# A change to a kernel

A Trainium2 kernel in Tile. Each change is traced through the code before it is run; then its result is given, and at the end why.

## The inputs

From the reference program:

~~~python
D_MODEL = 2048
BATCH = 1
SEQ = 512
DEPTH = 1
D_SSM = D_MODEL // 2
D_ATT = D_MODEL - D_SSM
SSM_HEADDIM = 64
SSM_HEADS = D_SSM // SSM_HEADDIM
SSM_GROUPS = 2
SSM_HPG = SSM_HEADS // SSM_GROUPS
SSM_STATE = 128
CONV_WIDTH = 4
CHUNK = 128
D_CONV = D_SSM + 2 * SSM_GROUPS * SSM_STATE
ATT_HEADDIM = 64
ATT_HEADS = D_ATT // ATT_HEADDIM
ATT_KV_HEADS = 2
ATT_QPK = ATT_HEADS // ATT_KV_HEADS
WINDOW = 128
D_KV = ATT_KV_HEADS * ATT_HEADDIM
PEER_HEADS = 8
PEER_KEYS = 128
PEER_EXPERTS = PEER_KEYS * PEER_KEYS
PEER_TOPK = 16
PEER_QDIM = 256
PEER_HALF = PEER_QDIM // 2
PEER_TOKEN_BLOCK = 128
N_MOD = 6
ALPHA = (2.0 * DEPTH) ** 0.25
BETA = (8.0 * DEPTH) ** -0.25
EPS = 1e-5
SPLIT_IDX = (D_SSM,
             D_SSM + D_CONV,
             D_SSM + D_CONV + SSM_HEADS,
             D_SSM + D_CONV + SSM_HEADS + D_ATT,
             D_SSM + D_CONV + SSM_HEADS + D_ATT + D_KV)
D_IN = SPLIT_IDX[-1] + D_KV
kernel_name = "hybrid_ssd_swa_peer_deepnorm_adaln"
~~~

The reference program's inputs, by name, type and shape:

~~~text
x: float32 [1, 512, 2048]
c: float32 [1, 2048]
w_ada: float32 [1, 2048, 12288]
b_ada: float32 [1, 12288]
w_in: float32 [1, 2048, 3856]
conv_w: float32 [1, 4, 1536]
conv_b: float32 [1, 1536]
dt_bias: float32 [1, 16]
a_log: float32 [1, 16]
d_skip: float32 [1, 16]
ssm_norm_g: float32 [1, 1024]
attn_sinks: float32 [1, 16]
attn_norm_g: float32 [1, 1024]
w_out: float32 [1, 2048, 2048]
ln1_g: float32 [1, 2048]
ln1_b: float32 [1, 2048]
peer_w_q: float32 [1, 2048, 2048]
peer_sub_keys: float32 [1, 8, 2, 128, 128]
peer_u: float32 [1, 16384, 2048]
peer_v: float32 [1, 16384, 2048]
ln2_g: float32 [1, 2048]
ln2_b: float32 [1, 2048]
~~~

## The kernel

This version passes the check below. Parts that the changes do not touch are left out, as marked.

~~~python
import math
from contextlib import ExitStack, nullcontext
import numpy as np
import concourse.bass as bass
import concourse.tile as tile
from concourse import mybir
from concourse.masks import make_identity
F32 = mybir.dt.float32
F32R = mybir.dt.float32r
F16 = mybir.dt.float16
I32 = mybir.dt.int32
U32 = mybir.dt.uint32
AF = mybir.ActivationFunctionType
ALU = mybir.AluOpType
AX = mybir.AxisListType
PSUM = bass.MemoryType.PSUM
P = 128
S = 512
D = 2048
NK = D // P
NB = S // P
H = 16
ALPHA = 2.0 ** 0.25
EPS = 1e-5
NEG = -1.0e30
LOW = -3.0e38
WAVE = ((0, 4), (4, 4), (8, 4), (12, 4))
SHARE = (4, 4, 8, 8)
RATE_X = 2
RATE_Z = 2.5
RATE_S = 0.6
EARLY_Q = 4
GATE2 = 5
TAIL = ((0, 1, 2, 3), (0, 2), (0,))
G_SCALE = 32768.0
GB = 1
T0 = GB * P
ND = NB - GB
NT = S - T0
U0 = 9
U1 = 112
C_C = 0
C_BADA = 16
C_CW = C_BADA + 64
C_CB = C_CW + 48
C_D = C_CB + 12
C_GS = C_D + 8
C_GA = C_GS + 8
C_L1G = C_GA + 8
C_L1B = C_L1G + 16
NCOL = C_L1B + 16
def make_plan():
    plan = [[] for _ in range(P)]
    def spread(kind, b, steps, t0, t1):
        done = 0
        for i in range(t0, t1):
            want = -(-steps * (i + 1 - t0) // (t1 - t0))
            plan[i].append((kind, b, want - done))
            done = want
# ... lines 60 to 69 left out
class Tags:
    def __init__(self, pool, default=2, **bufs):
        self.pool, self.default, self.bufs, self.alias = pool, default, bufs, {}
    def tile(self, shape, dt, name, tag):
        tag = self.alias.get(tag, tag)
        return self.pool.tile(shape, dt, name=name, tag=tag, bufs=self.bufs.get(tag, self.default))
class Ring:
    def __init__(self):
        self.slots, self.turn = {}, {}
    def add(self, pool, tag, *names):
        self.slots.setdefault(tag, []).extend((pool, n) for n in names)
    def tile(self, shape, dt, name, tag):
        n = self.turn.get(tag, 0)
        self.turn[tag] = n + 1
        pool, slot = self.slots[tag][n % len(self.slots[tag])]
        return pool.tile(shape, dt, name=name, tag=slot, bufs=1)
def body(ctx, tc, I, out, dbg=None):
    nc = tc.nc
    V, A, G, T = nc.vector, nc.scalar, nc.gpsimd, nc.tensor
    def dump(name, ap):
        if dbg is not None and name in dbg:
            nc.sync.dma_start(dbg[name], ap)
    ps = Ring()
    psp = ctx.enter_context(tc.tile_pool(name="psp", bufs=1, space=PSUM))
    ps.add(psp, "acc", "b0", "b1")
    ps.add(psp, "s", "b2", "b3")
    ps.add(psp, "po", "b4")
    ps.add(psp, "m", "b5", "b6")
    ps.add(psp, "pc", "b7")
    const = ctx.enter_context(tc.tile_pool(name="const", bufs=1))
    hp = ctx.enter_context(tc.tile_pool(name="hp", bufs=1))
    stp = ctx.enter_context(tc.tile_pool(name="stp", bufs=1))
    st = Ring()
# ... lines 103 to 106 left out
    cols = const.tile([P, NCOL], F32, name="cols")
    nc.sync.dma_start(cols, I["cols"])
    smallr = const.tile([P, 48], F32, name="smallr")
    nc.scalar.dma_start(smallr, I["small"].to_broadcast([P, 48]))
    ident = const.tile([P, P], F32, name="ident")
    make_identity(nc, ident)
    ones = const.tile([P, P], F32, name="ones")
    G.memset(ones, 1.0)
    triu = const.tile([P, P], F32, name="triu")
    G.affine_select(triu, ones, pattern=[[1, P]], compare_op=ALU.is_ge, fill=0.0, base=0, channel_multiplier=-1)
    iota = const.tile([P, P], F32, name="iota")
    G.iota(iota, pattern=[[1, P]], base=0, channel_multiplier=0, allow_small_or_imprecise_dtypes=True)
    iota16 = const.tile([P, P], F16, name="iota16")
    V.tensor_copy(iota16, iota)
    shift1 = const.tile([P, 16], F32, name="shift1")
    scale1 = const.tile([P, 16], F32, name="scale1")
    shift2 = const.tile([P, 16], F32, name="shift2")
    scale2 = const.tile([P, 16], F32, name="scale2")
    cs = const.tile([P, 16], F32, name="cs")
    g1s = tc.dram_tile([1, D], F32, name="g1s")
    g2s = tc.dram_tile([1, D], F32, name="g2s")
    xns = tc.dram_tile([NB, P, D], F32, name="xns")
    resid = tc.dram_tile([NB, P, D], F32, name="resid")
    gas = tc.dram_tile([P, P, NT], F32, name="gas")
    gds = tc.dram_tile([NT // 32, 32, P, 4, 32], F32, name="gds")
    ct_ = const.tile([P, 16], F32, name="ct_")
    ch = const.tile([P, 16], F32, name="ch")
# ... lines 134 to 136 left out
    def split(st, raw, shape, tag, gain=None):
        hi = st.tile(shape, F32R, name="hi", tag=tag + "hi")
        lo = st.tile(shape, F32R, name="lo", tag=tag + "lo")
        return hi, lo, split_into(hi, lo, raw, gain)
    def split_into(hi, lo, raw, gain=None):
        if gain is None:
            A.copy(hi, raw)
            return V.tensor_tensor(lo, raw, hi.bitcast(F32), ALU.subtract)
        else:
            A.activation(hi, raw, AF.Copy, scale=gain)
            return V.scalar_tensor_tensor(lo, raw, gain, hi.bitcast(F32), ALU.mult, ALU.subtract)
    def mm3(ps, lh, ll, rh, rl, start, stop):
        T.matmul(ps, lh, rh, start=start, stop=False)
        T.matmul(ps, lh, rl, start=False, stop=False)
        return T.matmul(ps, ll, rh, start=False, stop=stop)
    def rsq(pool, v, n, scale, tag):
        b = pool.tile([P, n], F32, name="rb", tag=tag + "b")
        t = pool.tile([P, n], F32, name="rt", tag=tag + "t")
        w = pool.tile([P, n], F32, name="rw", tag=tag + "w")
        V.tensor_scalar(b, v, scale, EPS, ALU.mult, ALU.add)
        A.sqrt(w, b)
        V.reciprocal(t, w)
        V.tensor_tensor(w, t, t, ALU.mult)
        V.tensor_tensor(w, w, b, ALU.mult)
        V.tensor_scalar(w, w, -0.5, 1.5, ALU.mult, ALU.add)
        V.tensor_tensor(t, t, w, ALU.mult)
        return t
    def ada(st, ps, ac, m, slot, dst, plus=None, pieces=((0, 1024), (1024, 1024))):
        for c0, w in pieces:
            n = 1024 // w
            acc = ac.tile([P, w], F32, name="acc", tag="ada")
            for k0 in range(0, 16, n):
                raw = st.tile([P, n, w], F32, name="wa", tag="raw" if (w == 512 and k0 // n % 2) else "rawa")
                nc.sync.dma_start(raw, I["w_ada"][k0 * P:(k0 + n) * P, m * D + c0:m * D + c0 + w].rearrange(
                    "(k p) c -> p k c", p=P))
                for kt in range(k0, k0 + n):
                    with tc.issue_after(pace[0]):
                        if kt == 0:
                            V.tensor_scalar(acc, raw[:, 0, :], cs[:, 0:1], None, ALU.mult)
                        else:
                            V.scalar_tensor_tensor(acc, raw[:, kt - k0, :], cs[:, kt:kt + 1], acc, ALU.mult, ALU.add)
                yield
            if plus is not None:
                pc = ps.tile([P, 512], F32, name="pc", tag="pc")
                for j in range(w // P):
                    T.matmul(pc[:, j:j + 1], acc[:, j * P:(j + 1) * P], ones[:, 0:1], start=True, stop=True)
                d0, dn = c0 // P, w // P
                V.scalar_tensor_tensor(dst[:, d0:d0 + dn], pc[:, :dn], plus,
                                       cols[:, C_BADA + slot * 16 + d0:C_BADA + slot * 16 + d0 + dn], ALU.add, ALU.add)
                continue
            for j in range(w // 512):
                osl = slice(c0 + j * 512, c0 + (j + 1) * 512)
                row = ac.tile([1, 512], F32, name="grow", tag="pre")
                nc.scalar.dma_start(row, I["bg"][slot:slot + 1, osl])
                pc = ps.tile([P, 512], F32, name="pc", tag="pc")
                T.matmul(pc[0:1, :], ones[:, 0:1], acc[:, j * 512:(j + 1) * 512], start=True, stop=True)
                V.tensor_tensor(row, pc[0:1, :], row, ALU.add)
                nc.scalar.dma_start(dst[:, osl], row)
    def run(gen):
        for _ in gen:
            pass
    pace = [None]
    def pump(gen, n):
        for _ in range(n):
            if next(gen, gen) is gen:
                return
    with ExitStack() as sa:
        mx = sa.enter_context(tc.tile_pool(name="mx", bufs=1))
        rt = Tags(sa.enter_context(tc.tile_pool(name="rt", bufs=2)), bT=1, cT=1, xdt=1, btok=1, cbm=1, hst=1, sc=1, sq=1, ada=1)
        win = I["w_in"]
        hhi = hp.tile([P, NK, S], F32R, name="hhi", tag="ahi")
        hlo = hp.tile([P, NK, S], F32R, name="hlo", tag="alo")
        turn = [0]
        def early(m, slot, dst, plus, d0, n):
            w, c0, step = n * P, d0 * P, 16 // n
            mv = SHARE[d0 // 4]
            acc = rt.tile([P, w], F32, name="acc", tag="ada")
            pc = ps.tile([P, 512], F32, name="pc", tag="pc")
            for k0 in range(0, NK, step):
                pool, tag = ((rt, "xdt"), (rt, "sc"), (mx, "ya0"), (mx, "ya1"))[turn[0] % 4]
                turn[0] += 1
                raw = pool.tile([P, step, w], F32, name="wa", tag=tag)
                nc.sync.dma_start(raw, I["w_ada"][k0 * P:(k0 + step) * P, m * D + c0:m * D + c0 + w].rearrange(
                    "(k p) c -> p k c", p=P))
                for k in range(step):
                    kk = k0 + k
                    if kk % mv == mv - 1:
                        T.matmul(pc[0:1, :w], cs[:, kk:kk + 1], raw[:, k, :], start=kk == mv - 1, stop=kk == NK - 1)
                    elif kk == 0:
                        V.tensor_scalar(acc, raw[:, 0, :], cs[:, 0:1], None, ALU.mult)
                    else:
                        V.scalar_tensor_tensor(acc, raw[:, k, :], cs[:, kk:kk + 1], acc, ALU.mult, ALU.add)
                yield
            row = rt.tile([1, w], F32, name="erow", tag="pre")
            A.copy(row, pc[0:1, :w])
            for j in range(n):
                T.matmul(pc[:, j:j + 1], acc[:, j * P:(j + 1) * P], ones[:, 0:1], start=True, stop=False)
                T.matmul(pc[:, j:j + 1], row[:, j * P:(j + 1) * P], ones[0:1, 0:1], start=False, stop=True)
            V.scalar_tensor_tensor(dst[:, d0:d0 + n], pc[:, :n], plus,
                                   cols[:, C_BADA + slot * 16 + d0:C_BADA + slot * 16 + d0 + n], ALU.add, ALU.add)
        def ada1(d0, n):
            yield from early(1, 1, scale1, 1.0, d0, n)
            yield from early(0, 0, shift1, 0.0, d0, n)
        def modulate(d0, n):
            for k in range(d0, d0 + n):
                xr = rt.tile([P, S], F32, name="xr", tag="t0")
                nc.scalar.dma_start(xr, I["xT"][:, k, :])
                A.activation(xr, xr, AF.Identity, scale=scale1[:, k:k + 1], bias=shift1[:, k:k + 1])
                split_into(hhi[:, k, :], hlo[:, k, :], xr)
        def partgemm(src, ps_tile, k0, n, tag="raw"):
            raw = st.tile([P, n, P], F32, name="wi", tag=tag)
            nc.sync.dma_start(raw, src[:, k0:k0 + n, :])
            hi, lo, ins = split(st, raw, [P, n, P], "w")
            pace[0] = ins.ins
            for k in range(n):
                kk = k0 + k
                mm3(ps_tile, hi[:, k, :], lo[:, k, :], hhi[:, kk, :], hlo[:, kk, :], kk == 0, kk == NK - 1)
        def colgemm(src, ps_tile, rate):
            for half in range(2):
                partgemm(src, ps_tile, half * 8, 8)
                due[0] += rate
                pump(rest, int(due[0]))
                due[0] -= int(due[0])
        def modrest():
            yield from ada(st, ps, rt, 2, 0, g1s)
            yield from ada(st, ps, rt, 4, 3, scale2, 1.0)
            yield from ada(st, ps, rt, 3, 2, shift2, 0.0, ((0, 1024),))
        rest = modrest()
        due = [0.0]
        yssd = mx.tile([P, 8, S], F32, name="yssd")
        hcw = mx.tile([P, 60], F32, name="hcw")
        V.tensor_scalar(hcw, cols[:, C_CW:C_CW + 60], 0.5, None, ALU.mult)
        def conv_silu(ci, pst, dst):
            pre = rt.tile([P, S + 3], F32, name="pre", tag="pre")
            G.memset(pre[:, 0:3], 0.0)
            A.copy(pre[:, 3:], pst)
            u = rt.tile([P, S], F32, name="cu", tag="t0")
            A.activation(u, pst, AF.Identity, scale=hcw[:, ci * 4 + 3:ci * 4 + 4], bias=hcw[:, 48 + ci:49 + ci])
            for w in range(3):
                V.scalar_tensor_tensor(u, pre[:, w:w + S], hcw[:, ci * 4 + w:ci * 4 + w + 1], u, ALU.mult, ALU.add)
            th = rt.tile([P, S], F32, name="th", tag="t1")
            A.activation(th, u, AF.Tanh)
            V.scalar_tensor_tensor(dst, th, 1.0, u, ALU.add, ALU.mult)
        gt_ = {}
        def group_tiles(g):
            gt_["bT"] = rt.tile([P, S], F32, name="bT", tag="bT")
            gt_["cT"] = rt.tile([P, S], F32, name="cT", tag="cT")
            return [gt_["bT"], gt_["cT"]] + [yssd[:, g * 4 + j, :] for j in range(4)]
        dsts = group_tiles(0)
        kT = mx.tile([P, P + S], F32, name="kT")
        G.memset(kT[:, :P], 0.0)
        pieces = WAVE
        run(ada1(*pieces[0]))
        modulate(*pieces[0])
        wave = [ps.tile([P, 512], F32, name=f"pw{i}", tag=("acc", "acc", "s", "s", "po", "m", "m")[i]) for i in range(7)]
        for q, (d0, n) in enumerate(pieces):
            end = q + 1 == len(pieces)
            ahead = iter(()) if end else ada1(*pieces[q + 1])
            for i in range(7):
                partgemm(win[i if i < 6 else 12], wave[i], d0, n, ("raw", "rawa")[i % 2])
                pump(ahead, 1)
                if end and i < 6:
                    conv_silu(i, wave[i], dsts[i])
                elif end:
                    A.copy(kT[:, P:], wave[i])
            if not end:
                run(ahead)
                modulate(*pieces[q + 1])
        vtok = mx.tile([P, NB, P], F32, name="vtok")
        dt = mx.tile([P, NB, H], F32, name="dt")
        pv = [ps.tile([P, 512], F32, name=f"pv{b}", tag="ssmm"[b]) for b in range(NB)]
        for qd in range(4):
            raw = st.tile([P, 4, 256], F32, name="wv", tag="raw")
            nc.sync.dma_start(raw, I["w_vdt"][:, qd * 4:qd * 4 + 4, :])
            hi, lo, ins = split(st, raw, [P, 4, 256], "w")
            for b in range(NB):
                for k in range(4):
                    kk = qd * 4 + k
                    sl = slice(b * P, (b + 1) * P)
                    mm3(pv[b][:, :256], hhi[:, kk, sl], hlo[:, kk, sl], hi[:, k, :], lo[:, k, :], kk == 0, kk == NK - 1)
        for b in range(NB):
            A.copy(vtok[:, b, :], pv[b][:, :P])
            V.tensor_tensor(dt[:, b, :], pv[b][:, P:P + H], smallr[:, 0:H], ALU.add)
        sp = [mx.tile([P, NB, H], F32, name=f"sp{i}") for i in range(4)]
# ... lines 321 to 334 left out
        an = mx.tile([P, H], F32, name="an")
        A.activation(an, smallr[:, H:2 * H], AF.Exp)
        da = mx.tile([P, NB, H], F32, name="da")
        V.scalar_tensor_tensor(da, dt, -1.0, an[:, None, :].to_broadcast([P, NB, H]), ALU.mult, ALU.mult)
        acol = mx.tile([P, NB, H], F32, name="acol")
        dte = mx.tile([P, NB, H], F32, name="dte")
        cd = mx.tile([P, NB, H], F32, name="cd")
        daf = da.rearrange("p c h -> p (c h)")
        pc = ps.tile([P, 512], F32, name="pc", tag="m")
        T.matmul(pc[:, 0:64], triu, daf, start=True, stop=True)
        T.matmul(pc[:, 64:128], ones, daf, start=True, stop=True)
        V.tensor_copy(acol.rearrange("p c h -> p (c h)"), pc[:, 0:64])
        V.tensor_copy(cd.rearrange("p c h -> p (c h)"), pc[:, 64:128])
        V.tensor_tensor(dte, cd, acol, ALU.subtract)
        A.activation(dte, dte, AF.Exp)
        A.activation(cd, cd, AF.Exp)
        pr = ps.tile([P, 512], F32, name="pr", tag="m")
        for b in range(NB):
            T.matmul(pr[:H, b * P:(b + 1) * P], da[:, b, :], triu, start=True, stop=True)
        asplit = mx.tile([P, S], F32R, name="asplit")
        pick = mx.tile([P, H], F32R, name="pick")
# ... lines 356 to 360 left out
        def ssd_tokens(i):
            g = ssd["g"]
            src = ssd["bT"] if i == 0 else yssd[:, g * 4 + i - 2, :]
            pt = ps.tile([P, 512], F32, name="pt", tag="m")
            for b in range(NB):
                T.transpose(pt[:, b * P:(b + 1) * P], src[:, b * P:(b + 1) * P], ident)
            if i == 0:
                btok, cbm = ssd["btok"], ssd["cbm"]
                V.tensor_copy(btok.rearrange("p c n -> p (c n)"), pt)
                pcb = ps.tile([P, 512], F32, name="pcb", tag="m")
                for b in range(NB):
                    sl = slice(b * P, (b + 1) * P)
                    T.matmul(pcb[:, sl], ssd["bT"][:, sl], ssd["cT"][:, sl], start=True, stop=True)
                V.tensor_tensor(cbm, pcb.rearrange("p (c l) -> p c l", l=P),
                                triu[:, None, :].to_broadcast([P, NB, P]), ALU.mult)
            else:
                hh = g * 8 + (i - 2) * 2
                V.tensor_tensor(
# ... lines 379 to 381 left out
        def ssd_begin(g, bT, cT):
            ssd.update(g=g, bT=bT, cT=cT)
            ssd["xdt"] = rt.tile([P, NB, S], F32, name="xdt", tag="xdt")
            ssd["btok"] = rt.tile([P, NB, P], F32, name="btok", tag="btok")
            ssd["cbm"] = rt.tile([P, NB, P], F32, name="cbm", tag="cbm")
            ssd["hst"] = rt.tile([P, 3, S], F32, name="hst", tag="hst")
        def ssd_states():
            g, xdt, hst = ssd["g"], ssd["xdt"], ssd["hst"]
            for b in range(NB - 1):
                xd = rt.tile([P, S], F32, name="xd", tag="t0")
                V.tensor_tensor(xd.rearrange("p (r q) -> p r q", q=64), xdt[:, b, :].rearrange("p (r q) -> p r q", q=64),
                                dte[:, b, g * 8:g * 8 + 8].unsqueeze(2).to_broadcast([P, 8, 64]), ALU.mult)
                pst = ps.tile([P, 512], F32, name="pst", tag="m")
                T.matmul(pst, ssd["btok"][:, b, :], xd, start=True, stop=True)
                if b == 0:
                    V.tensor_copy(hst[:, 0, :], pst)
                else:
                    hm = rt.tile([P, S], F32, name="hm", tag="t1")
# ... lines 400 to 403 left out
        def ssd_heads(j):
            g, xdt, hst, cbm, cT = ssd["g"], ssd["xdt"], ssd["hst"], ssd["cbm"], ssd["cT"]
            py = ps.tile([P, 512], F32, name="py", tag="po")
            for r in range(2):
                h = g * 8 + j * 2 + r
                pa = ps.tile([P, 512], F32, name="par", tag="s")
                T.matmul(pa, pick[:48, h:h + 1].to_broadcast([48, P]), asplit[:48, :], start=True, stop=True)
                e = rt.tile([P, S], F32, name="e", tag="e")
                for b in range(NB):
                    sl = slice(b * P, (b + 1) * P)
                    A.activation(e[:, sl], pa[:, sl], AF.Relu, scale=-1.0, bias=acol[:, b, h:h + 1])
                A.activation(e, e, AF.Exp, scale=-1.0)
                ct = rt.tile([P, 3 * P], F32, name="ct", tag="ct")
                A.activation(ct, pa[:, P:], AF.Exp)
                V.tensor_tensor(e, e, cbm.rearrange("p c l -> p (c l)"), ALU.mult)
                V.tensor_tensor(ct, ct, cT[:, P:], ALU.mult)
                hs = slice((j * 2 + r) * 64, (j * 2 + r + 1) * 64)
                for b in range(NB):
                    sl = slice(b * P, (b + 1) * P)
                    T.matmul(py[r * 64:(r + 1) * 64, sl], xdt[:, b, hs], e[:, sl], start=True, stop=b == 0)
                    if b > 0:
                        T.matmul(py[r * 64:(r + 1) * 64, sl], hst[:, b - 1, hs], ct[:, (b - 1) * P:b * P], start=False, stop=True)
            yv = yssd[:, g * 4 + j, :]
            V.scalar_tensor_tensor(yv, yv, cols[:, C_D + g * 4 + j:C_D + g * 4 + j + 1], py, ALU.mult, ALU.add)
# ... lines 428 to 431 left out
        for n, i in enumerate((2, 3, 4, 5, 0, 1)):
            if n == 4:
                dsts = group_tiles(1)
            pa = ps.tile([P, 512], F32, name="pa", tag="acc")
            colgemm(win[6 + i], pa, RATE_X)
            conv_silu(6 + i, pa, dsts[i] if i < 2 else yssd[:, 2 + i, :])
            if n < 4:
                ssd_heads(n)
        ya = [mx.tile([P, 4, S], F32, name=f"ya{i}", tag=f"ya{i}") for i in range(2)]
        yatt = [ya[i // 4][:, i % 4, :] for i in range(8)]
        mask = mx.tile([P, 2, 256], F32, name="mask")
        mk1 = mask[:, 1, :]
        G.memset(mk1, 0.0)
        G.affine_select(mk1, mk1, pattern=[[-1, 256]], compare_op=ALU.is_ge, fill=NEG, base=P, channel_multiplier=1)
        G.affine_select(mk1, mk1, pattern=[[1, 256]], compare_op=ALU.is_ge, fill=NEG, base=-1, channel_multiplier=-1)
        G.affine_select(mask[:, 0, :], mk1, pattern=[[1, 256]], compare_op=ALU.is_ge, fill=NEG, base=-P, channel_multiplier=0)
        rsum = mx.tile([P, 8], F32, name="rsum")
        G.memset(rsum, 0.0)
        def square_sum(c, y):
            sq = rt.tile([P, S], F32, name="sq", tag="sq")
            A.activation(sq, y, AF.Square)
            pc = ps.tile([P, 512], F32, name="pq", tag="m")
            for b in range(NB):
                T.matmul(pc[:, b:b + 1], sq[:, b * P:(b + 1) * P], ones[:, 0:1], start=True, stop=True)
            V.tensor_tensor(rsum[:, c:c + NB], rsum[:, c:c + NB], pc[:, 0:NB], ALU.add)
        probs = {}
        def scores(i):
            pa = ps.tile([P, 512], F32, name="pa", tag="acc")
            colgemm(win[13 + i], pa, RATE_Z)
            q = rt.tile([P, S], F32, name="q", tag="t1")
            A.copy(q, pa)
            sc = rt.tile([P, NB, 2, 256], F32, name="sc", tag="xdt" if i % 2 else "sc")
            for b0 in (0, 2):
                pS = [ps.tile([P, 512], F32, name=f"pS{r}", tag="s") for r in range(2)]
                for b in (b0, b0 + 1):
                    for r in range(2):
                        rs = slice(r * 64, (r + 1) * 64)
                        T.matmul(pS[r][:, (b - b0) * 256:(b - b0 + 1) * 256], q[rs, b * P:(b + 1) * P],
                                 kT[rs, b * P:b * P + 256], start=True, stop=True)
                mk = mask if b0 == 0 else mask[:, 1:2, :].to_broadcast([P, 2, 256])
                for r in range(2):
                    V.scalar_tensor_tensor(sc[:, b0:b0 + 2, r, :], pS[r].rearrange("p (b k) -> p b k", b=2), 0.125,
                                           mk, ALU.mult, ALU.add)
            mm = rt.tile([P, NB, 2], F32, name="mm", tag="mm")
# ... lines 476 to 478 left out
            es = rt.tile([P, NB, 2], F32, name="es", tag="es")
# ... lines 480 to 482 left out
            sm = rt.tile([P, NB, 2], F32, name="sm", tag="sm")
# ... lines 484 to 490 left out
        def values(i):
            sc, sm = probs.pop(i)
            po = ps.tile([P, 512], F32, name="po", tag="po")
            for b in range(NB):
                pp = ps.tile([P, 512], F32, name="pp", tag="m")
                for r in range(2):
                    V.tensor_scalar(sc[:, b, r, :], sc[:, b, r, :], sm[:, b, r:r + 1], None, ALU.mult)
                    for kb in range(2):
                        if b == 0 and kb == 0:
                            continue
                        T.transpose(pp[:, (r * 2 + kb) * P:(r * 2 + kb + 1) * P], sc[:, b, r, kb * P:(kb + 1) * P], ident)
                pT = rt.tile([P, 4, P], F32, name="pT", tag="e")
                if b == 0:
                    A.copy(pT[:, 1, :], pp[:, P:2 * P])
                    A.copy(pT[:, 3, :], pp[:, 3 * P:4 * P])
                else:
                    A.copy(pT.rearrange("p a l -> p (a l)"), pp)
                for r in range(2):
                    od = po[r * 64:(r + 1) * 64, b * P:(b + 1) * P]
                    vs = slice(r * 64, (r + 1) * 64)
                    if b > 0:
                        T.matmul(od, vtok[:, b - 1, vs], pT[:, r * 2, :], start=True, stop=False)
                    T.matmul(od, vtok[:, b, vs], pT[:, r * 2 + 1, :], start=b == 0, stop=True)
            V.tensor_copy(yatt[i], po)
            square_sum(4, yatt[i])
        def gate(i):
            pa = ps.tile([P, 512], F32, name="pa", tag="acc")
            colgemm(win[21 + i], pa, RATE_Z)
            zh = rt.tile([P, S], F32, name="zh", tag="t0")
            th = rt.tile([P, S], F32, name="zt", tag="t1")
            A.activation(zh, pa, AF.Copy, scale=0.5)
            A.activation(th, pa, AF.Tanh, scale=0.5)
            V.scalar_tensor_tensor(th, th, 1.0, zh, ALU.add, ALU.mult)
            V.tensor_tensor(yssd[:, i, :], yssd[:, i, :], th, ALU.mult)
            square_sum(0, yssd[:, i, :])
        ssd_begin(1, dsts[0], dsts[1])
        for i in (0, 2, 3, 4, 5):
            ssd_tokens(i)
        ssd_states()
        scores(0)
        ssd_heads(0)
# ... lines 532 to 534 left out
        ssd_heads(3)
        for i in range(1, 8):
            scores(i)
            values(i - 1)
            if i != 4:
                gate(i if i < 4 else i - 1)
        values(7)
        gate(7)
        run(rest)
        rms = const.tile([P, 8], F32, name="rms")
        V.tensor_copy(rms, rsq(rt, rsum, 8, 1.0 / 1024, "q"))
        for i in range(8):
            split_into(hhi[:, i, :], hlo[:, i, :], yatt[i], cols[:, C_GA + i:C_GA + i + 1])
        for i in range(8):
            split_into(hhi[:, 8 + i, :], hlo[:, 8 + i, :], yssd[:, i, :], cols[:, C_GS + i:C_GS + i + 1])
    st.slots["raw"] += st.slots["rawa"]
    keep = ctx.enter_context(tc.tile_pool(name="keep", bufs=1))
    h2t = keep.tile([P, D], F32, name="h2t")
    gacc = keep.tile([P, D], F32, name="gacc")
    exi = keep.tile([P, P], I32, name="exi")
    adot = keep.tile([P, P], F32, name="adot")
    gw0 = keep.tile([P, P], F32, name="gw0")
    ps.slots["acc"] = [(psp, f"b{n}") for n in range(6)]
    ps.slots["m"] = ps.slots["pc"] = [(psp, "b6"), (psp, "b7")]
    h2hi, h2lo = hhi, hlo
    def colgemm2(src, ps_tile, c0, c1=S):
        for half in range(2):
            raw = st.tile([P, 8, P], F32, name="wu", tag="raw")
            nc.sync.dma_start(raw, src[:, half * 8:half * 8 + 8, :])
            hi, lo, ins = split(st, raw, [P, 8, P], "w")
            pace[0] = ins.ins
            for k in range(8):
                kk = half * 8 + k
                mm3(ps_tile, hi[:, k, :], lo[:, k, :], h2hi[:, kk, c0:c1], h2lo[:, kk, c0:c1], kk == 0, kk == NK - 1)
        return hi, lo, ins
    with ExitStack() as sb:
        xb = sb.enter_context(tc.tile_pool(name="xb", bufs=1))
        rt = Tags(sb.enter_context(tc.tile_pool(name="rtB", bufs=2)), t1=5, ada=1)
        g1 = xb.tile([P, D], F32, name="g1")
        xres = xb.tile([P, NB, D], F32, name="xres")
        stats = xb.tile([P, NB, 4, 6], F32, name="stats")
        mv = xb.tile([P, NB, 2], F32, name="mv")
        st.slots["rawa"] = [(xb, "ra0"), (xb, "ra1")]
        gc = xb.tile([P, 16], F32, name="gc")
        bc = xb.tile([P, 16], F32, name="bc")
        shifting = ada(st, ps, rt, 3, 2, shift2, 0.0, ((1024, 1024),))
        def queries(hc):
            pa = ps.tile([P, 512], F32, name="pq", tag="acc")
            colgemm2(I["w_q"][hc], pa[:, :2 * P], 0, 2 * P)
            A.copy(gacc[:, hc * S:hc * S + 2 * P], pa[:, :2 * P])
        def norm1(b):
            V.bn_aggr(mv[:, b, :], stats[:, b, :, :])
            rs = rsq(rt, mv[:, b, 1:2], 1, 1.0, "l")
            sl = slice(b * P, (b + 1) * P)
            for q in range(4):
                xq = xres[:, b, q * 512:(q + 1) * 512]
                V.tensor_scalar(xq, xq, mv[:, b, 0:1], rs[:, 0:1], ALU.subtract, ALU.mult)
                pt = ps.tile([P, 512], F32, name="pt", tag="m")
                for k in range(4):
                    T.transpose(pt[:, k * P:(k + 1) * P], xres[:, b, (q * 4 + k) * P:(q * 4 + k + 1) * P], ident)
                hT = rt.tile([P, 4, P], F32, name="hT", tag="hT")
                for k in range(4):
                    kk = q * 4 + k
                    if k < 3:
                        A.activation(hT[:, k, :], pt[:, k * P:(k + 1) * P], AF.Identity,
                                     scale=gc[:, kk:kk + 1], bias=bc[:, kk:kk + 1])
                    else:
                        V.tensor_scalar(hT[:, k, :], pt[:, k * P:(k + 1) * P], gc[:, kk:kk + 1], bc[:, kk:kk + 1],
                                        ALU.mult, ALU.add)
# ... lines 604 to 606 left out
                if b < GB:
                    pb = ps.tile([P, 512], F32, name="pb", tag="m")
# ... lines 609 to 612 left out
        for tbs, dc in [(t, d) for t in ((0, 1), (2, 3)) for d in range(4)]:
            dsl = slice(dc * 512, (dc + 1) * 512)
            t1 = {}
            for half in (1, 0):
                pa = {b: ps.tile([P, 512], F32, name=f"po{b}", tag="acc") for b in tbs}
                for q in range(4):
                    raw = st.tile([P, 2, 512], F32, name="wo", tag="raw")
                    nc.sync.dma_start(raw, I["w_out"][dc, half * 2 + q // 2][:, q % 2 * 2:q % 2 * 2 + 2, :])
                    hi, lo, ins = split(st, raw, [P, 2, 512], "w")
                    pace[0] = ins.ins
                    for b in tbs:
                        sl = slice(b * P, (b + 1) * P)
                        for k in range(2):
                            kk = (1 - half) * 8 + q * 2 + k
                            mm3(pa[b], hhi[:, kk, sl], hlo[:, kk, sl], hi[:, k, :], lo[:, k, :],
                                q == 0 and k == 0, q == 3 and k == 1)
                    if dc or tbs[0]:
                        due[0] += RATE_S
                        pump(shifting, int(due[0]))
                        due[0] -= int(due[0])
                if tbs[0] and dc == 3 and half == 0:
                    for hc in range(EARLY_Q):
                        queries(hc)
                if half == 1:
                    if tbs[0] == 0:
                        nc.scalar.dma_start(g1[:, dsl], g1s[0:1, dsl].to_broadcast([P, 512]))
                    for b in tbs:
                        nc.scalar.dma_start(xres[:, b, dsl], I["x"][b * P:(b + 1) * P, dsl])
                for b in tbs:
                    if half == 1:
                        t1[b] = rt.tile([P, 512], F32, name="t1", tag="t1")
# ... lines 644 to 651 left out
            if tbs[0] and dc == 0:
                run(shifting)
                V.tensor_tensor(gc, cols[:, C_L1G:C_L1G + 16], scale2, ALU.mult)
                V.tensor_tensor(bc, cols[:, C_L1B:C_L1B + 16], scale2, ALU.mult)
# ... lines 656 to 659 left out
    yg = Tags(ctx.enter_context(tc.tile_pool(name="yg", bufs=1)), row=3, gl=2)
    pending, count = [], [0]
    def consume(after):
        n, row = pending.pop(0)
        e = n % P
        if n == P:
            A.activation(adot, adot, AF.Gelu)
            V.tensor_tensor(adot, adot, gw0, ALU.mult)
        with tc.issue_after(after):
            if n < P:
                V.scalar_tensor_tensor(gacc, row, 1.0, h2t, ALU.mult, ALU.mult, accum_out=adot[:, e:e + 1])
            elif e == 0:
                V.tensor_scalar(gacc, row, adot[:, 0:1], None, ALU.mult)
            else:
                V.scalar_tensor_tensor(gacc, row, adot[:, e:e + 1], gacc, ALU.mult, ALU.add)
    def fetch(pace, after, lag):
        while len(pending) > lag:
            consume(after)
        if count[0] == 2 * P:
            while pending:
                consume(after)
            return
        n = count[0]
        count[0] += 1
        row = yg.tile([P, D], F32, name="row", tag="row")
        G.tensor_copy(row[:, 0:1], pace)
        G.indirect_dma_start(out=row, out_offset=None, in_=I["u" if n < P else "v"],
                             in_offset=bass.IndirectOffsetOnAxis(ap=exi[:, n % P:n % P + 1], axis=0))
        pending.append((n, row))
    stq = ctx.enter_context(tc.tile_pool(name="stq", bufs=1))
    st.add(stq, "raw", "r4", "r5")
    st.slots["rawa"] = st.slots["raw"]
    st.add(stq, "whi", "h2")
    st.add(stq, "wlo", "l2")
    with ExitStack() as sc_:
        sel = sc_.enter_context(tc.tile_pool(name="sel", bufs=1))
        rt = Tags(sc_.enter_context(tc.tile_pool(name="rtC", bufs=2)), best=1, pos=1, gsm=1, pf=1, gq=1, oj=4,
                  qT=3, gb=1, tr0=1, tr1=1, tr2=1, gf0=1, gf1=1, gf2=1)
        rt.alias = {"ada": "gq", "pre": "qT", "oi": "qT", "keyT": "oj", "o1": "oj", "pu": "oj"}
        vals = sel.tile([P, NB, 16, 16], F32, name="vals")
        idx = sel.tile([P, NB, 16, 16], F32, name="idx")
        gate2 = ada(st, ps, rt, 5, 1, g2s)
        def top16(dv, di, src, n):
            s2 = rt.tile([P, 256], F32, name="s2", tag="s2")
            V.max(dv[:, 0:8], src)
            V.max_index(di[:, 0:8], dv[:, 0:8], src)
            V.match_replace(out=s2[:, :n], in_to_replace=dv[:, 0:8], in_values=src, imm_value=LOW)
            V.max(dv[:, 8:16], s2[:, :n])
            V.max_index(di[:, 8:16], dv[:, 8:16], s2[:, :n])
        lrow = []
        for n in range(2):
            r = yg.tile([P, D], F32, name="lrow", tag="row")
            nc.scalar.dma_start(r, I["rows"][n:n + 1, :].to_broadcast([P, D]))
            lrow.append(r)
        for b in range(NB):
            xr = yg.tile([P, D], F32, name="xr", tag="row")
            nc.scalar.dma_start(xr, xns[b])
            G.tensor_tensor(xr, xr, lrow[0], ALU.mult)
            G.tensor_tensor(xr, xr, lrow[1], ALU.add)
            nc.scalar.dma_start(resid[b], xr)
        for hc in range(16):
            pa = ps.tile([P, 512], F32, name="pa", tag="acc")
            c0 = 2 * P if hc < EARLY_Q else 0
            colgemm2(I["w_q"][hc], pa[:, c0:], c0)
            if hc >= GATE2:
                pump(gate2, 3)
            keyT = rt.tile([P, P], F32, name="keyT", tag="keyT")
            nc.scalar.dma_start(keyT, I["keysT"][:, hc, :])
            qT = gacc[:, hc * S:hc * S + S] if hc < EARLY_Q else rt.tile([P, S], F32, name="qT", tag="qT")
            A.copy(qT[:, c0:], pa[:, c0:])
            pS = ps.tile([P, 512], F32, name="pS", tag="m")
            iu = rt.tile([P, NB, 16], U32, name="iu", tag="iu")
            for b in range(NB):
                T.matmul(pS[:, b * P:(b + 1) * P], qT[:, b * P:(b + 1) * P], keyT, start=True, stop=True)
            for b in range(NB):
                top16(vals[:, b, hc, :], iu[:, b, :], pS[:, b * P:(b + 1) * P], P)
            V.tensor_copy(idx[:, :, hc, :], iu)
        dump("vals", vals)
        dump("idx", idx)
        run(gate2)
        gw = sel.tile([P, NB, P], F32, name="gw")
        isel = sel.tile([P, NB, P], F32, name="isel")
        jsel = sel.tile([P, NB, P], F32, name="jsel")
        def second_topk(b):
            vv = vals[:, b, :, :].rearrange("p (h c) k -> p h c k", c=2)
            ii = idx[:, b, :, :].rearrange("p (h c) k -> p h c k", c=2)
            best = rt.tile([P, 8, 16], F32, name="best", tag="best")
            pos = rt.tile([P, 8, 16], U32, name="pos", tag="pos")
            for h in range(8):
                cand = rt.tile([P, 16, 16], F32, name="cand", tag="cand")
                V.tensor_tensor(cand, vv[:, h, 0, :].unsqueeze(2).to_broadcast([P, 16, 16]),
                                vv[:, h, 1, :][:, None, :].to_broadcast([P, 16, 16]), ALU.add)
                top16(best[:, h, :], pos[:, h, :], cand.rearrange("p a b -> p (a b)"), 256)
                yield
            pu = rt.tile([P, 8, 16], U32, name="pu", tag="pu")
            pf = rt.tile([P, 8, 16], F32, name="pf", tag="pf")
            for which, (dst, op, arg) in enumerate(((isel, ALU.logical_shift_right, 4), (jsel, ALU.bitwise_and, 15))):
                V.tensor_scalar(pu, pos, arg, None, op)
                V.tensor_copy(pf, pu)
                for h in range(8):
                    eq = rt.tile([P, 16, 16], F32, name="eq", tag="cand")
# ... lines 761 to 764 left out
                    if h % 2:
                        yield
            if b < GB:
                V.scalar_tensor_tensor(exi, isel[:, b, :], 128.0, jsel[:, b, :], ALU.mult, ALU.add)
            gb = (gw0 if b < GB else gw[:, b, :]).rearrange("p (h k) -> p h k", k=16)
            V.tensor_tensor(gb, best, best[:, :, 0:1].to_broadcast([P, 8, 16]), ALU.subtract)
            A.activation(gb, gb, AF.Exp)
            sm = rt.tile([P, 8], F32, name="gsm", tag="gsm")
            V.tensor_reduce(sm, gb, AX.X, ALU.add)
            V.reciprocal(sm, sm)
            V.tensor_tensor(gb, gb, sm.unsqueeze(2).to_broadcast([P, 8, 16]), ALU.mult)
            yield
        def build_g(b):
            tr = []
            for n, src in enumerate((isel, jsel, gw)):
                pt = ps.tile([P, 512], F32, name="ptg", tag="m")
                T.transpose(pt[:, :P], src[:, b, :], ident)
                t = rt.tile([P, P], F32, name=f"tr{n}", tag=f"tr{n}")
# ... lines 783 to 787 left out
            g16 = rt.tile([P, P], F16, name="g16", tag="gb")
            ghi = rt.tile([P, P], F32, name="ghi", tag="gf0")
# ... lines 790 to 794 left out
            def onehots(k):
                oj = rt.tile([P, 2, P], F16, name="oj", tag="oj")
                oi = rt.tile([P, 2, 2, P], F16, name="oi", tag="oi")
                for tt in range(2):
                    t = k * 2 + tt
                    A.activation(oj[:, tt, :], iota16, AF.Abs, bias=jT[:, t:t + 1])
                    for n in range(2):
                        V.tensor_scalar(oi[:, tt, n, :], iota16, iT[:, t:t + 1], parts[n][:, t:t + 1], ALU.is_equal, ALU.mult)
                A.activation(oj, oj, AF.Relu, scale=-1.0, bias=ones[:, 0:1])
                return oj, oi
            def gather(k, oj, oi, pg):
                for tt in range(2):
                    for n in range(2):
                        T.matmul(pg[:, (k % 2 * 2 + tt) * P:(k % 2 * 2 + tt + 1) * P], oj[:, tt, :], oi[:, tt, n, :],
                                 start=n == 0, stop=n == 1)
            def keep_g(k, pg):
                t4 = k // 2
                if t4 % 8 == 0:
                    gq[0] = rt.tile([P, P, 32], F32, name="gq", tag="gq")
                A.activation(gq[0][:, :, t4 % 8 * 4:t4 % 8 * 4 + 4], pg.rearrange("p (t i) -> p i t", t=4), AF.Copy,
                             scale=1.0 / G_SCALE)
                if t4 % 8 == 7:
                    nc.scalar.dma_start(gds[(b - GB) * 4 + t4 // 8].rearrange("g j i t -> j g (i t)"),
                                        gq[0].rearrange("p (g i) t -> p g (i t)", i=4))
            hot, pgs = {}, {}
            for k in range(64 + 2):
                if k < 64:
                    hot[k] = onehots(k)
                if 0 <= k - 1 < 64:
                    if (k - 1) % 2 == 0:
                        pg = ps.tile([P, 512], F32, name="pg", tag="m")
                    gather(k - 1, *hot.pop(k - 1), pg)
                    pgs[k - 1] = pg
                if k >= 2 and (k - 2) % 2 == 1:
                    keep_g(k - 2, pgs.pop(k - 2))
                yield
        def dense_u(i):
            pa = ps.tile([P, 512], F32, name="pa", tag="acc")
            hl = colgemm2(I["uT"][i], pa[:, :NT], T0)
            gl = yg.tile([P, NT], F32, name="gl", tag="gl")
            A.activation(gl, pa[:, :NT], AF.Gelu)
            nc.scalar.dma_start(gas[i], gl)
            return hl
        choose = [second_topk(b) for b in range(NB)]
        build = [build_g(b) for b in range(GB, NB)]
        plan = make_plan()
        for i in range(U1):
            hl = dense_u(i)
            for kind, b, n in plan[i]:
                pump(choose[b] if kind == "c" else build[b - GB], n)
            if i >= U0:
                for _ in range(1 + (i % 10 == 9)):
                    fetch(hl[1].bitcast(F32)[:, 0, 0:1], hl[2].ins, 1)
        for gen in choose + build:
            run(gen)
    with ExitStack() as sv:
        rt = Tags(sv.enter_context(tc.tile_pool(name="rtD", bufs=2)))
        wv = sv.enter_context(tc.tile_pool(name="wv", bufs=1))
        wp3 = wv.tile([P, 2, 4, NT], F32R, name="wp3")
        fst = wv.tile([P, NB, 4, 6], F32, name="fst")
        fmv = wv.tile([P, NB, 2], F32, name="fmv")
        slots = [wp3]
        def weights(gi):
            w = rt.tile([P, 4, NT], F32, name="w", tag="w")
            nc.scalar.dma_start(w, gas[gi * 4:gi * 4 + 4].rearrange("i j t -> j i t"))
            gt = rt.tile([P, NT // 32, 4, 32], F32, name="gt", tag="gt")
            nc.scalar.dma_start(gt.rearrange("p q i t -> p q (i t)"), gds[:, gi].rearrange("q j i t -> j q (i t)"))
            wr = w.rearrange("p i (q t) -> p q i t", t=32)
            for i in range(4):
                V.tensor_tensor(wr[:, :, i, :], wr[:, :, i, :], gt[:, :, i, :], ALU.mult)
            wp = slots[gi % 3]
            split_into(wp[:, 0], wp[:, 1], w)
            return wp
        def finish(b, y, spread):
            V.bn_aggr(fmv[:, b, :], fst[:, b, :, :])
            q = rsq(rt, fmv[:, b, 1:2], 1, 1.0, "f")
            for hf in range(4):
                sl = slice(hf * 512, (hf + 1) * 512)
                V.scalar_tensor_tensor(y[:, sl], y[:, sl], fmv[:, b, 0:1], l2g[:, sl], ALU.subtract, ALU.mult)
                if hf in spread:
                    A.activation(y[:, sl], y[:, sl], AF.Copy, scale=q[:, 0:1])
                    G.tensor_tensor(y[:, sl], y[:, sl], l2b[:, sl], ALU.add)
                else:
                    V.scalar_tensor_tensor(y[:, sl], y[:, sl], q[:, 0:1], l2b[:, sl], ALU.mult, ALU.add)
                eng = nc.sync if hf % 2 else nc.scalar
                eng.dma_start(out[b * P:(b + 1) * P, sl], y[:, sl])
        def big(src):
            r = yg.tile([P, D], F32, name="big", tag="row")
            nc.scalar.dma_start(r, src)
            return r
# ... lines 885 to 891 left out
        yacc = hp.tile([P, NB, D], F32, name="yacc", tag="ahi")
        l2g = yacc[:, ND, :]
        wpr = hp.tile([P, 2, 2, 4, NT], F32R, name="wpr", tag="alo")
# ... lines 895 to 898 left out
        for sg in range(16):
            last = sg == 15
            for dc in range(4):
                dsl = slice(dc * 512, (dc + 1) * 512)
                pa = [ps.tile([P, 512], F32, name=f"pv{b}", tag="acc") for b in range(ND)]
                final = last and dc == 3
                hls = []
                for part in range(2):
                    gi = sg * 2 + part
                    hl = []
                    for n in range(2):
                        raw = st.tile([P, 2, 512], F32, name="wvv", tag="raw")
                        nc.sync.dma_start(raw, I["vT"][gi, dc][:, 2 * n:2 * n + 2, :])
                        if final and part + n == 2:
                            hi = rt.tile([P, 2, 512], F32R, name="hi", tag="w")
                            lo = rt.tile([P, 2, 512], F32R, name="lo", tag="gt")
                            hl.append((hi, lo, split_into(hi, lo, raw)))
                        else:
                            hl.append(split(st, raw, [P, 2, 512], "w"))
                    hls += hl
                    if final:
                        continue
                    for b in range(ND):
                        sl = slice(b * P, (b + 1) * P)
                        for i in range(4):
                            hi, lo = hl[i // 2][:2]
# ... lines 925 to 933 left out
                for b in range(ND):
                    if final:
                        sl = slice(b * P, (b + 1) * P)
                        for i in range(8):
                            w, (hi, lo) = ws[sg * 2 + i // 4], hls[i // 2][:2]
                            with tc.issue_after(done[0]) if done[0] else nullcontext():
                                ins = mm3(pa[b], w[:, 0, i % 4, sl], w[:, 1, i % 4, sl], hi[:, i % 2, :], lo[:, i % 2, :],
                                          i == 0, i == 7)
# ... lines 942 to 946 left out
                    if last:
                        t = rt.tile([P, 512], F32, name="tl", tag="lrow")
# ... lines 949 to 955 left out
                    if sg == 14:
                        r = rt.tile([P, 512], F32, name="rs", tag="lrow")
# ... lines 958 to 975 left out
    cs = np.ascontiguousarray
# ... lines 977 to 1019 left out
def kernel(**inputs):
# ... lines 1021 to 1024 left out
    aps = {n: nc.dram_tensor(n, t.shape, mybir.dt.from_np(t.dtype), kind="ExternalInput").ap()
           for n, t in arrays.items()}
    out = nc.dram_tensor("out", (S, D), F32, kind="ExternalOutput").ap()
# ... lines 1028 to 1033 left out
~~~

## The check

Each version is built for the chip and then run in the instruction-level simulator with its race detector on. The run must end, and the outputs must be finite and agree with the reference within bounds. A version can fail by a data race, a semaphore race, a deadlock, NaN or inf, wrong values, a read of memory that it has not written, or a refusal by the build. The simulator fills memory that was never written with NaN and refuses most reads of bytes that still belong to an earlier tile. Tile gives a tile its slot at its first write; tiles of one tag take their slots in the order in which the code first writes them, while other ready work may be reordered; a deadlock over slots is found when the kernel is built.

## Change 1, to the kernel above

~~~diff
--- before.py
+++ after.py
@@ -30,7 +30,7 @@
 RATE_Z = 2.5
 RATE_S = 0.6
 EARLY_Q = 4
-GATE2 = 5
+GATE2 = (30, 100)
 TAIL = ((0, 1, 2, 3), (0, 2), (0,))
 G_SCALE = 32768.0
 GB = 1
@@ -721,8 +721,6 @@
             pa = ps.tile([P, 512], F32, name="pa", tag="acc")
             c0 = 2 * P if hc < EARLY_Q else 0
             colgemm2(I["w_q"][hc], pa[:, c0:], c0)
-            if hc >= GATE2:
-                pump(gate2, 3)
             keyT = rt.tile([P, P], F32, name="keyT", tag="keyT")
             nc.scalar.dma_start(keyT, I["keysT"][:, hc, :])
             qT = gacc[:, hc * S:hc * S + S] if hc < EARLY_Q else rt.tile([P, S], F32, name="qT", tag="qT")
@@ -736,7 +734,6 @@
             V.tensor_copy(idx[:, :, hc, :], iu)
         dump("vals", vals)
         dump("idx", idx)
-        run(gate2)
         gw = sel.tile([P, NB, P], F32, name="gw")
         isel = sel.tile([P, NB, P], F32, name="isel")
         jsel = sel.tile([P, NB, P], F32, name="jsel")
@@ -842,10 +839,12 @@
             hl = dense_u(i)
             for kind, b, n in plan[i]:
                 pump(choose[b] if kind == "c" else build[b - GB], n)
+            if GATE2[0] <= i < GATE2[1]:
+                pump(gate2, 1)
             if i >= U0:
                 for _ in range(1 + (i % 10 == 9)):
                     fetch(hl[1].bitcast(F32)[:, 0, 0:1], hl[2].ins, 1)
-        for gen in choose + build:
+        for gen in choose + build + [gate2]:
             run(gen)
     with ExitStack() as sv:
         rt = Tags(sv.enter_context(tc.tile_pool(name="rtD", bufs=2)))
~~~

### Trace

1. The diff by hunk.
   - `GATE2` goes from 5 to the pair (30, 100).
   - The pump of `gate2` leaves the `hc` loop.
   - `run(gate2)` leaves the place before `gw`, `isel` and `jsel`.
   - The dense loop gains `pump(gate2, 1)` for i in 30..99, after the plan's pumps, and the last `run` loop gains `gate2`.
   - The generator touches `acc` (tag "ada"), `raw` (ring "rawa"), `row` (tag "pre"), `pc` (ring "pc") and the DRAM tile `g2s`.

2. Names and types. `GATE2` is indexed only in the new condition, and the old scalar use is gone. `gate2` is made before the loop with the same `st`, `ps` and `rt`, all still open. Nothing undefined appears.

3. Trip count. Default pieces are (0,1024) and (1024,1024), so n = 1024 // 1024 = 1 and each piece yields 16 times. Pumps at i=30..45 do k0=0..15 of piece 0. The pump at i=46 runs the piece-0 tail (two `pc` matmuls, two `row` DMAs) and starts piece 1 with a new `acc`. Pumps at i=46..61 do its 16 steps, and i=62 runs its tail. Later pumps return at once. `g2s` is thus fully written inside the scope. The lines that read it are not printed, but the printed writes come before the `sv` scope.

4. Ordering on VectorE. The `acc` operations sit under `tc.issue_after(pace[0])`. `colgemm2` sets `pace[0]` to the low-part instruction of the current `dense_u`, which precedes the pump in code. This edge points backward only and closes no loop.

5. The `raw` ring. `st.slots["rawa"] = st.slots["raw"]` shares the slots, while `turn` is counted per tag. Can a `gate2` raw tile land on a slot that a `dense_u` tile holds? It can, but each earlier tile is released by its own split, which needs nothing from `gate2`. The shape [P,1,1024] is 4 KiB, like [P,8,128]. Only waiting results.

6. Tag "ada". The alias map is `{"ada": "gq", "pre": "qT", ...}`, and "gq" is absent from the `Tags` keywords for this pool except as `gq=1`, so one slot exists. Before the change, `acc` was finished by `run(gate2)` before any `build_g` ran. `keep_g` now uses the same slot in the same loop: `gq[0] = rt.tile([P, P, 32], F32, name="gq", tag="gq")` whenever `t4 % 8 == 0`. It holds that slot until the DMA at `t4 % 8 == 7`, which is 16 k steps.

7. Do the lifetimes interleave? `build_g` has 64 + 2 yields for each of three blocks, 198 in all. Part of `make_plan` is left out, so exact trips are unknown. Spread over the 112 trips this is about 2 steps per trip, hence a new `gq` tile about every 8 trips. With all builds spread evenly over any range that takes in i=31..62, `acc` lives for 16 trips and would span a `gq` first write. Only a plan with no such write in i=31..62 escapes. That would need the builds almost wholly after i=62 (198 steps in 50 trips) or done before i=30.

8. Is interleaving alone harmful? Take an open `gq` tile A at i=30. `acc` waits for A's DMA. A's remaining one-hots, gathers and copies do not read `acc`, so ready work can be issued ahead and A can finish. That direction is not yet a cycle.

9. The other direction. `acc` is first written, then `keep_g` must first write tile B within the 16 trips. B waits for `acc` to be released, which happens after the second matmul `T.matmul(pc[0:1, :], ones[:, 0:1], acc[:, j * 512:(j + 1) * 512], ...)` at the piece tail. That matmul needs `pc`, and `ps.slots["m"] = ps.slots["pc"] = [(psp, "b6"), (psp, "b7")]` puts `pc` in b6 or b7. The `pg` tiles of `build_g` are tag "m" in the same two banks, and those already created come before `pc` in the per-slot order.

10. The loop by hand. `pg` n sits in b6, and `keep_g` reads it while writing B's first columns, blocked on `acc`. `pg` n+1 in b7 is read by the next `keep_g`, also into B and blocked. `pg` n+2 and later ones queue for b6 and b7. At i=46 `pc` queues behind them in one of the banks. So B waits for `acc`, `acc` for the `pc` matmul, `pc` for `pg`, and `pg` for the copy into B. No reordering breaks this, since every link is a slot or a data dependency. Piece 1 (46..62) offers the same cycle again.

11. Other places. `row` under "pre" maps to "qT" with 3 slots. Its old users have ended after the `hc` loop, so it is free. The `pc` operands are those of the passing version: fp32, one bank, SBUF inputs. No new data access lacks ordering, and sizes fit: `acc` is 4 KiB in a 16 KiB slot.

12. Weighing. The slot cycle through "gq" and b6/b7 is the single fault. It depends on hidden plan lines only for whether a `gq` tile starts during i=31..62, which the step count makes very likely. The forecast is a deadlock over slots, found at build.

Verdict before the run: it deadlocks (chance of passing: 10 in 100).

### Result

The version deadlocked.

~~~text
DeadlockException: Deadlock detected!
Tile yacc_20387 (needed by I-20389, InstDMACopy from kernel.py::895) is waiting for a slot of tag 'ahi' of pool 'hp' (bufs=1); all of that tag's slots are held by hhi_108.
Tile pg_11009 (needed by I-11010, InstMatmult from kernel.py::805) is waiting for a slot of tag 'b7' of pool 'psp' (bufs=1); all of that tag's slots are held by pg_10789.
Tile oi_11102 (needed by I-11104, InstTensorScalarPtr from kernel.py::799) is waiting for a slot of tag 'qT' of pool 'rtC' (bufs=3); all of that tag's slots are held by oi_10988, oi_11001, oi_11016.
Tile pg_11110 (needed by I-11111, InstMatmult from kernel.py::805) is waiting for a slot of tag 'b6' of pool 'psp' (bufs=1); all of that tag's slots are held by pg_10899.
Tile oj_11116 (needed by I-11118, InstActivation from kernel.py::797) is waiting for a slot of tag 'oj' (without tag= or offset=, a tile's tag is its name) of pool 'rtC' (bufs=4); all of that tag's slots are held by oj_10987, oj_11000, oj_11015, oj_11101.
Tile gq_10904 (needed by I-10905, InstActivation from kernel.py::811) is waiting for a slot of tag 'gq' (without tag= or offset=, a tile's tag is its name) of pool 'rtC' (bufs=1); all of that tag's slots are held by acc_10569.
Tile wu_12427 (needed by I-12428, InstDMACopy from kernel.py::563) is waiting for a slot of tag 'r4' of pool 'stq' (bufs=1); all of that tag's slots are held by wa_12417.
Tile wa_12749 (needed by I-12750, InstDMACopy from kernel.py::170) is waiting for a slot of tag 'r1' of pool 'stp' (bufs=1); all of that tag's slots are held by wu_12566.
Tile wa_12869 (needed by I-12870, InstDMACopy from kernel.py::170) is waiting for a slot of tag 'r2' of pool 'stp' (bufs=1); all of that tag's slots are held by wu_12652.
Tile hi_12654 (needed by I-12656, InstTensorCopy from kernel.py::143) is waiting for a slot of tag 'h2' of pool 'stq' (bufs=1); all of that tag's slots are held by hi_12459.
[cut]
~~~

## Trying a fix

Steps 9 and 10 found this: gq_10904 waits for acc_10569, while pg_10789 and pg_10899 hold b7 and b6 against the `pc` of the tail. The message is cut before any `pc` line. `acc` must leave "gq"; a 2 KiB `acc` fits the existing "qT" slots without more SBUF.

~~~diff
--- before.py
+++ after.py
@@ -696,8 +696,8 @@
         rt = Tags(sc_.enter_context(tc.tile_pool(name="rtC", bufs=2)), best=1, pos=1, gsm=1, pf=1, gq=1, oj=4,
                   qT=3, gb=1, tr0=1, tr1=1, tr2=1, gf0=1, gf1=1, gf2=1)
-        rt.alias = {"ada": "gq", "pre": "qT", "oi": "qT", "keyT": "oj", "o1": "oj", "pu": "oj"}
+        rt.alias = {"ada": "qT", "pre": "qT", "oi": "qT", "keyT": "oj", "o1": "oj", "pu": "oj"}
         vals = sel.tile([P, NB, 16, 16], F32, name="vals")
         idx = sel.tile([P, NB, 16, 16], F32, name="idx")
-        gate2 = ada(st, ps, rt, 5, 1, g2s)
+        gate2 = ada(st, ps, rt, 5, 1, g2s, pieces=tuple((c, 512) for c in range(0, D, 512)))
         def top16(dv, di, src, n):
             s2 = rt.tile([P, 256], F32, name="s2", tag="s2")
~~~

`gq` no longer waits for `acc`, so `keep_g` can free b6 and b7 for `pc`. Four pieces of 8 yields keep the 32 steps, ending at i=62, and `acc` fits a 2 KiB slot. The new risk is "qT" pressure: `acc`, `row` and one pending `oi` take its three slots, but that `oi` can be gathered without its successor. Hidden plan lines that leave several builds suspended would weaken this, yet one `gq` slot already makes that unlikely. Chance of passing: 86 in 100.

The patched version passed the check.

The pass confirms that `acc` can share "qT" with `row` and `oi`, and that the pool still fits; the patched version was not run on a chip. It cures the fault for the check and keeps the pumps at i=30..62. It gives up one of the three "qT" slots to `acc` while a piece is live, so fewer `oi` tiles can be in flight. The forecast's remark on suspended builds guessed at left-out plan lines. The two edits were not tested apart.

## Why change 1 failed

The rule is in the check: a tile takes its slot at its first write, and tiles of one tag are first written in code order. A one-slot tag must therefore not be held by a tile whose release needs a bank that waits for the tag's next tile. Before the change `run(gate2)`, placed before `gw` and ahead of any `build_g`, kept the two users of "gq" apart.

On a chip. The build stops while the instructions are being ordered, so no program exists and nothing reaches a chip.

The trace in hindsight. The forecast was right, and steps 6, 9 and 10 decided it. The result settles step 7's doubt: a `gq` tile did have to start while `acc` was live; that had rested on the left-out part of `make_plan`.

False, step 11: "Its old users have ended after the `hc` loop, so it is free." The alias sends "oi" to "qT" too, and the message shows all 3 slots held by `oi_10988`, `oi_11001` and `oi_11016`. The tag is shared, not free; the patched version passes with `acc` there as well.

False as a general statement, step 5: "each earlier tile is released by its own split, which needs nothing from `gate2`". That holds for the `wu` tiles of `dense_u` only as far as the data of the split goes; the slot of its `hi` can wait too, as `hi_12654` does for 'h2'. The `wa` tiles lie in the same slots, and a `wa` tile is released by its multiply into `acc`; `wu_12427` waits for 'r4' held by `wa_12417`.

False in a detail without bearing on the verdict, step 3: "two `row` DMAs". For each of its two column halves the tail loads `row` from `I["bg"]` and stores it to `g2s`, so a piece has four.

Recounted and correct: 16 yields per piece, 198 steps, 16 k steps per `gq`.

To carry over. When a generator is moved from a finished block into a loop that interleaves it with others, resolve every tag alias and shared PSUM slot list, and check whether a tile that fills a tag's last slot stays live across the other generator's first write to that tag, while its own release needs a slot or bank that the other generator cannot give up before that write.
